# A change to a kernel

A Trainium2 kernel in raw Bass. Each change is traced through the code before it is run; then its result is given, and at the end why.

## The inputs

From the reference program:

~~~python
D_MODEL = 1024
BATCH = 1
SEQ = 256
DEPTH = 2
GRID_W = 64
CTX_LEN = 256
HEAD_DIM = 64
A_HEADS = 4
A_VDIM = 2 * HEAD_DIM
A_WIDTH = A_HEADS * A_VDIM
B_HEADS = 8
B_KV_HEADS = 2
B_REP = B_HEADS // B_KV_HEADS
B_WIDTH = B_HEADS * HEAD_DIM
A_Q_COLS = A_HEADS * 2 * HEAD_DIM
A_K_COLS = A_HEADS * 2 * HEAD_DIM
A_V_COLS = A_WIDTH
B_Q_COLS = B_HEADS * HEAD_DIM
B_K_COLS = B_KV_HEADS * HEAD_DIM
B_V_COLS = B_KV_HEADS * HEAD_DIM
IN_COLS = A_Q_COLS + A_K_COLS + A_V_COLS + B_Q_COLS + B_K_COLS + B_V_COLS
IN_SPLITS = (A_Q_COLS,
             A_Q_COLS + A_K_COLS,
             A_Q_COLS + A_K_COLS + A_V_COLS,
             A_Q_COLS + A_K_COLS + A_V_COLS + B_Q_COLS,
             A_Q_COLS + A_K_COLS + A_V_COLS + B_Q_COLS + B_K_COLS)
MIX_WIDTH = A_WIDTH + B_WIDTH
CONV_WIDTH = 3
MLP_HIDDEN = 4 * D_MODEL
ROPE_THETA = 10000.0
ROPE_FREQS = HEAD_DIM // 4
Q_BLOCK = 128
N_EVEN = (DEPTH + 1) // 2
N_ODD = DEPTH // 2
N_MOD = 6
EPS = 1e-6
DEPTH_2 = 1
def setup_inputs(seed=0):
    out = dict(first_inputs(seed))
    for name, value in second_inputs(seed + 1).items():
        if name != "x":
            out[name + "_2"] = value
    return out
def setup_inputs(seed=0):
    import zlib
    import numpy as np
    out = dict(_drawn_inputs(seed))
    spreads = {}
    factors = {'diff_lambda': 8.0,
     'diff_subln_g': 8.0,
     'q_norm_g': 8.0,
     'k_norm_g': 8.0,
     'conv_b': 8.0,
     'moba_q_gain_2': 5.832,
     'moba_k_gain_2': 4.59,
     'ffn_norm_g_2': 8.0,
     'peer_w_q_2': 3.982,
     'peer_sub_keys_2': 3.956,
     'peer_u_2': 4.364,
     'peer_v_2': 3.966}
    for name, (base, spread) in spreads.items():
        noise = np.random.default_rng([zlib.crc32(name.encode()), seed]).standard_normal(out[name].shape)
        drawn = base * np.exp(spread * noise) if base else spread * noise
        out[name] = __import__('jax').numpy.asarray(drawn.astype(out[name].dtype))
    for name, factor in factors.items():
        out[name] = (out[name] * factor).astype(out[name].dtype)
    return out
~~~

## The kernel

This version passes the check below. Parts that the changes do not touch are left out, as marked.

~~~python
from contextlib import ExitStack, contextmanager
import numpy as np
import concourse.bass as bass
from concourse import mybir
F32 = mybir.dt.float32
F32R = mybir.dt.float32r
U32 = mybir.dt.uint32
ALU = mybir.AluOpType
ACT = mybir.ActivationFunctionType
AX_X = mybir.AxisListType.X
P = 128
T = 256
D = 1024
KC = D // P
# ... lines 15 to 18 left out
LAM_INIT = 0.2
EPS = 1e-6
HEAD = 64
SCALE = HEAD ** -0.5
N_EXP = 128
TOPK = 16
# ... lines 25 to 31 stand in the diff
          ("conv_in", 24), ("conv_out", 8), ("mlp1", 64), ("in2_qk", 16), ("in2_v", 12), ("in2_gates", 24),
          ("ret_out", 8), ("moba_out", 4), ("out2", 8), ("peer_q", 16), ("peer_keys", 2),
          ("peer_u", N_EXP), ("peer_v", N_EXP)]
FIRST_UNIT = {}
N_UNITS = 0
for _name, _n in STAGES:
    FIRST_UNIT[_name] = N_UNITS
    N_UNITS += _n
SPLIT_STAGES = ("mlp0", "conv_in", "mlp1", "in2_qk", "in2_v", "in2_gates", "peer_q", "peer_u", "peer_v")
# ... lines 41 to 50 left out
CONST = {}
N_CONST = 0
for _name, _n in (("ident", P), ("mean_d", P), ("mean_64", P), ("mean_128", P), ("rot_2d", P), ("rot_1d", P),
                  ("iota", P), ("iota16", TOPK), ("cos_2d", T), ("sin_2d", T), ("cos_1d", T), ("sin_1d", T)):
    CONST[_name] = N_CONST
    N_CONST += _n
# ... lines 57 to 62 stand in the diff
    def add(self, k=1):
        self.n += k
        return self.now()
    def now(self):
        return self.n if self.i is None else self.i * self.per + self.n
@contextmanager
def rolled(eng, trips, counts):
    was = {c: c.n for c, _ in counts}
    with eng.Fori(0, trips) as i:
        for c, per in counts:
            c.i, c.per = i, per
        yield i
        for c, per in counts:
            assert c.n - was[c] == per, (c.n, was[c], per)
    for c, per in counts:
        c.i, c.n = None, was[c] + per * trips
def build(nc, stream, x_t, ctx_t, params, consts, decay, lam_in, rel_bias, onehot, dist_mask, bias_rows, out):
    with ExitStack() as ctx:
        at = {}
        def sb(name, shape, dt=F32):
# ... lines 83 to 90 stand in the diff
        ring_hi = sb("ring_hi", [P, RING, UNIT], F32R)
        arena = sb("arena", [P, N_EXP * T])
        late = sb("late", [P, 4096])
        resid = sb("resid", [P, KC, T])
        h = sb("h", [P, KC, T])
        par = sb("par", [P, N_PARAM])
        cst = sb("cst", [P, N_CONST])
# ... lines 98 to 107 stand in the diff
        def const(name, n=P):
            return cst[:, CONST[name]:CONST[name] + n]
        def area(at, *shape):
            size = int(np.prod(shape))
            a = arena[:, at:at + size]
            if len(shape) == 2:
                a = a.rearrange("p (a b) -> p a b", b=shape[1])
            if len(shape) == 3:
                a = a.rearrange("p (a b c) -> p a b c", b=shape[1], c=shape[2])
# ... lines 117 to 129 left out
        h_hi_3 = late_r[:, :].rearrange("p (a b) -> p a b", a=KC)
# ... lines 131 to 159 left out
        act_e = area(0, N_EXP, T)
        QUARTER = 3 * N_EXP * T // 4
        sco = area(QUARTER, 2, 16, P)
        cand = area(QUARTER + 4096, 8, TOPK * TOPK)
        hot = area(QUARTER + 6144, P, TOPK)
        mod_row = late[:, 2048:3072].rearrange("p (b n) -> p b n", b=2)
        bias = late[:, 0:2048].rearrange("p (h k) -> p h k", h=8)
        rowbuf = late[:, 3072:3072 + DIST]
        relb = late[:, 3456:3464]
        lamb = late[:, 3464:3720].rearrange("p (a n) -> p a n", a=4)
# ... lines 170 to 180 stand in the diff
        best_v = late[:, 3584:3712].rearrange("p (h k) -> p h k", h=8)
        best_u = late[:, 3712:3840].bitcast(U32)
# ... lines 183 to 189 stand in the diff
        sc1p = small[:, 104:120].rearrange("p (k c) -> p k c", c=2)
        gs, bs = small[:, 120:128], small[:, 128:136]
# ... lines 192 to 197 stand in the diff
        units_begun = sem("units_begun")
        full = [sem(f"full{b}") for b in range(8)]
        emptied = [sem(f"emptied{b}") for b in range(8)]
        params_in = sem("params_in")
        inputs = sem("inputs")
        bias_in = sem("bias_in")
# ... lines 204 to 229 left out
        mod_cols = sem("mod_cols")
        row_ready = sem("row_ready")
        row_out = sem("row_out")
        dec_in = sem("dec_in")
        block1_done = sem("block1_done")
# ... lines 235 to 248 stand in the diff
            return value if i is None else i * per + value
        def unit_hi(act, u, i=None):
            s = u % RING
            act.wait_ge(landed[s], at_trip(i, 16 * TRIP // RING, 16 * (u // RING + 1)))
            act.activation(ring_hi[:, s, :], ring[:, s, :], ACT.Copy).then_inc(hi_ready, 1)
        def unit_lo(eng, u, i=None):
            s = u % RING
            eng.wait_ge(hi_ready, at_trip(i, TRIP, SPLIT_NO[u]))
            eng.tensor_tensor(ring_lo[:, s, :], ring[:, s, :], ring_hi[:, s, :],
                              ALU.subtract).then_inc(lo_ready[s], 1)
        block = ctx.enter_context(nc.Block())
        @block.tensor
        def _(pe):
            fills = [Count() for _ in range(8)]
            n_h, n_h_lo = Count(), Count()
            n_centred, n_squared, n_summed = Count(), Count(), Count()
            def start_fill(b):
                if fills[b].i is not None:
                    assert fills[b].n > 0
                if fills[b].n:
                    pe.wait_ge(emptied[b], fills[b].now())
# ... lines 270 to 278 left out
            def k_tile(u, rhs, bank, i=None):
                w = unit(u, i)
                start_fill(bank)
                for kc in range(KC):
                    r = rhs(kc)
                    n = r.shape[-1]
# ... lines 285 to 287 left out
                m.then_inc(full[bank], 1)
                fills[bank].add()
            def h_tile(u, h_hi, bank, i=None, first=False):
                w_hi, w_lo = split_unit(u, i)
                start_fill(bank)
                for w, x in ((w_hi, h_hi), (w_hi, h_lo), (w_lo, h_hi)):
                    if first and x is h_lo:
                        pe.wait_ge(h_lo_ready, n_h_lo.now())
                    if w is w_lo:
                        wait_unit_lo(u, i)
                    for kc in range(KC):
                        begin = w is w_hi and x is h_hi and kc == 0
                        m = pe.matmul(ps[:, bank, 0:T], w[:, kc * P:(kc + 1) * P], x[:, kc, :], start=begin,
                                      stop=w is w_lo and kc == KC - 1)
                        if begin:
                            m.then_inc(units_begun, 1)
                m.then_inc(full[bank], 1)
                fills[bank].add()
            def ones_sum(name, src, bank, n):
# ... lines 307 to 310 left out
                m.then_inc(full[bank], 1)
                fills[bank].add()
            def one(bank, lhs, rhs, shape):
                start_fill(bank)
                pe.matmul(shape, lhs, rhs, start=True, stop=True).then_inc(full[bank], 1)
                fills[bank].add()
            def wait_h():
                pe.wait_ge(h_dve, n_h.add())
                pe.wait_ge(h_act, n_h.now())
# ... lines 320 to 324 left out
            def ada_rows(u, i=None, between=None):
                for g in range(2):
# ... lines 327 to 335 left out
                    m.then_inc(full[4 + g], 1)
# ... lines 337 to 339 left out
                for g in range(2):
                    pe.wait_ge(emptied[4 + g], fills[4 + g].now())
# ... lines 342 to 345 left out
                    m.then_inc(full[6 + g], 1)
# ... lines 347 to 350 left out
            def ada_units(m):
# ... lines 352 to 361 left out
                if m % 2 == 1:
                    t.then_inc(full[7], 1)
                    fills[7].add()
            def ada_columns():
                pe.wait_ge(emptied[7], fills[7].now())
# ... lines 367 to 369 left out
                t.then_inc(full[7], 1)
# ... lines 371 to 376 left out
            def projections(src, wide):
# ... lines 378 to 396 left out
                m.then_inc(full[6], 1)
                fills[6].add()
            def v_units(u, n_units, lhs, n_tok):
                for tt in range(n_tok):
                    start_fill(tt)
                for k4 in range(4):
                    w = unit(u + k4)
                    for k2 in range(2):
                        kc = 2 * k4 + k2
                        for tt in range(n_tok):
# ... lines 407 to 410 left out
                            elif kc == KC - 1:
                                m.then_inc(full[tt], 1)
                for tt in range(n_tok):
                    fills[tt].add()
            def h_v_units(u, h_hi):
                for tt in range(2):
                    start_fill(tt)
                for k4 in range(4):
                    w_hi, w_lo = split_unit(u + k4)
                    for w, x in ((w_hi, h_hi), (w_hi, h_lo), (w_lo, h_hi)):
                        if w is w_lo:
                            wait_unit_lo(u + k4)
                        for k2 in range(2):
                            kc = 2 * k4 + k2
                            for tt in range(2):
# ... lines 426 to 431 left out
                                elif w is w_lo and kc == KC - 1:
                                    m.then_inc(full[tt], 1)
# ... lines 434 to 436 left out
            def attention(n_maps, scores, keys_of, at_t, values, between=None):
                for m in range(n_maps + 1):
# ... lines 439 to 442 left out
                    if m >= 1:
# ... lines 444 to 449 left out
                        t.then_inc(full[b], 1)
                        fills[b].add()
                        if k % 2 == 1:
                            pe.wait_ge(emptied[4], fills[4].now())
                            pe.wait_ge(emptied[5], fills[5].now())
# ... lines 455 to 457 left out
            pe.wait_ge(emptied[4], fills[4].now())
            pe.wait_ge(emptied[5], fills[5].now())
# ... lines 460 to 480 left out
            def values_a(hd):
# ... lines 482 to 486 left out
                m.then_inc(full[b], 1)
# ... lines 488 to 495 left out
            def values_b(hd):
# ... lines 497 to 503 left out
                if g == 1:
                    m.then_inc(full[b], 1)
# ... lines 506 to 522 left out
            def mean_half(half, bank, src, ready, count):
# ... lines 524 to 528 left out
                if half == 1:
                    m.then_inc(full[bank], 1)
# ... lines 531 to 539 left out
            def rows_in(u, i, w_hi, w_lo, x_hi, x_lo, x_lo_ready, x_no, first, last):
                for w, x in ((w_hi, x_hi), (w_lo, x_hi), (w_hi, x_lo)):
# ... lines 542 to 546 left out
                    for n in range(KC):
# ... lines 548 to 551 left out
                        elif end and n % 2 == 1:
                            m.then_inc(full[n // 2], 1)
# ... lines 554 to 606 left out
            pe.wait_ge(emptied[4], fills[4].now())
            pe.wait_ge(emptied[5], fills[5].now())
# ... lines 609 to 621 left out
            for hd in range(9):
                if hd < 8:
# ... lines 624 to 627 left out
                    pe.matmul(ps[:, b, T:T + P], zz[r, 4 + hd // 2, P:T], zz[r, hd // 2, P:T],
                              start=True, stop=True).then_inc(full[b], 1)
                    fills[b].add()
                if hd >= 1:
# ... lines 632 to 637 left out
                    pe.matmul(ps[:, b, P:T], rv[:, 1, k * P:(k + 1) * P], sdec[:, k % 2, T:T + P], start=False,
                              stop=True, skip_group_check=True).then_inc(full[b], 1)
# ... lines 640 to 656 left out
            def values_m(hd):
# ... lines 658 to 661 left out
                r = slice(HEAD * g, HEAD * (g + 1))
# ... lines 663 to 666 left out
                if g == 1:
                    m.then_inc(full[b], 1)
# ... lines 669 to 674 left out
            for n in range(4):
                w = unit(FIRST_UNIT["moba_out"] + n)
                for half in range(2):
# ... lines 678 to 684 left out
                    m.then_inc(full[b], 1)
                    fills[b].add()
            mark["moba_out"] = (fills[4].n, fills[5].n)
# ... lines 688 to 691 left out
            with rolled(pe, 2, [(fills[4], 4), (fills[5], 4)]) as i:
                for n in range(8):
                    h_tile(FIRST_UNIT["peer_q"] + n, h_hi_3, 4 + n % 2, i, n == 0)
            pe.wait_ge(emptied[4], fills[4].now())
            pe.wait_ge(emptied[5], fills[5].now())
            for un in range(2):
                w = unit(FIRST_UNIT["peer_keys"] + un)
                for tt in range(2):
                    for g4 in range(2):
                        b = 2 * tt + g4
                        start_fill(b)
                        for q in range(4):
                            hc = 8 * un + 4 * g4 + q
                            m = pe.matmul(ps[:, b, q * P:(q + 1) * P], qp[:, hc, tt * P:(tt + 1) * P],
                                          w[:, (hc % 8) * P:(hc % 8 + 1) * P], start=True, stop=True)
                            if tt == 0 and g4 == 0 and q == 0:
# ... lines 708 to 718 stand in the diff
                for tt in range(2):
# ... lines 720 to 743 stand in the diff
                        m.then_inc(units_begun, 1)
                wait_unit_lo(u, i)
                for n in range(KC):
                    m = pe.matmul(ps[:, n, 0:T], w_lo[:, n * P:(n + 1) * P], e_hi[:, e % 4, :], start=False,
# ... lines 748 to 755 stand in the diff
            with rolled(pe, N_EXP // 8 - 2, []) as i:
                for e in range(8):
                    expert_rows(8 + e, i)
            for e in range(N_EXP - 8, N_EXP):
                expert_rows(e, last=e == N_EXP - 1)
        @block.scalar
        def _(act):
            drains = {4: Count(), 5: Count()}
            steps = Count()
            act.dma_start(par[:, :], params).then_inc(params_in, 16)
            for dst, src in ((relb[0:32, :], rel_bias), (oneh[0:32, :], onehot), (dmask[0:8, :], dist_mask),
                             (lamb, lam_in), (cst[:, :], consts), (resid[:, :, :], x_t), (z, ctx_t)):
                act.dma_start(dst, src).then_inc(inputs, 16)
# ... lines 769 to 774 left out
            act.dma_start(bias_rows, rowbuf[0:8, :].unsqueeze(1).broadcast_to([8, P, DIST])).then_inc(row_out, 16)
            def drain(b, dst, func=ACT.Copy, n=T, **kw):
                act.wait_ge(full[b], drains[b].add())
                act.activation(dst, ps[:, b, 0:n], func, **kw).then_inc(emptied[b], 1)
            with rolled(act, EARLY_ADA // 8, [(drains[4], 1), (drains[5], 1)]):
                for g in range(2):
                    act.wait_ge(full[4 + g], drains[4 + g].add())
                    act.activation(mod_row[0:2, g, :], ps[0:2, 4 + g, :], ACT.Copy).then_inc(emptied[4 + g], 1)
            act.wait_ge(row_out, 16)
            toeplitz = bass.AP(bias_rows.tensor, bias_rows.offset + P - 1, [[DIST - 1, P], [P * DIST, 8], [1, T]])
            act.dma_start(bias, toeplitz).then_inc(bias_in, 16)
            n_norm, n_var, n_act_step = Count(), Count(), Count()
# ... lines 787 to 793 left out
            for kc in range(KC):
                m = act.activation(hcat[:, kc, 0:T], z[:, kc, :], ACT.Identity, scale=sc1p[:, kc, 1:2],
# ... lines 796 to 801 left out
            act.wait_ge(emptied[4], drains[4].now())
# ... lines 803 to 806 left out
            def attention(n_maps, exp_of, evac_of, between=None):
                for m in range(n_maps + 1):
# ... lines 809 to 813 left out
                    if m >= 1:
                        k = m - 1
                        b = 4 + k % 2
                        act.wait_ge(full[b], drains[b].add())
# ... lines 818 to 827 left out
            def evac_ab(k, b):
                hd, qt = divmod(k, 2)
                act.activation(attn_t[:, hd % 2, :, qt * P:(qt + 1) * P],
                               ps[:, b, :].rearrange("p (a b) -> p a b", a=4), ACT.Copy).then_inc(emptied[b], 1)
# ... lines 832 to 836 left out
            for n in range(KC):
                drain(4 + n % 2, branch[:, n, :], ACT.Identity, scale=mod[0][:, G1 + n, 0:1])
# ... lines 839 to 847 left out
            def half_h(scale, bias_, h_hi):
# ... lines 849 to 854 left out
                act.activation(h_hi[:, 4:8, :], h[:, 4:8, :], ACT.Copy).then_inc(h_act, 1)
            def mlp(l):
                u0 = FIRST_UNIT[f"mlp{l}"]
                def hidden(j):
                    b = 4 + j % 2
                    act.wait_ge(full[b], drains[b].add())
                    act.activation(hid[:, j % 2, :], ps[:, b, 0:T], ACT.Relu).then_inc(emptied[b], 1)
                    act.wait_ge(emptied[b], drains[b].now())
                    act.activation(hid2[:, j % 2, :], hid[:, j % 2, :], ACT.Square).then_inc(hid_ready, 1)
                with rolled(act, HID_TILES // 4, [(drains[4], 2), (drains[5], 2)]) as i:
# ... lines 865 to 871 left out
            def split_and_drain(stage, n, dst, func=ACT.Copy, i=None, ahead=True):
                if ahead:
                    unit_hi(act, FIRST_UNIT[stage] + n + 2, i)
                drain(4 + n % 2, dst, func)
# ... lines 876 to 881 left out
            with rolled(act, 2, [(drains[4], 4), (drains[5], 4)]) as i:
                for n in range(8):
                    split_and_drain("conv_in", n, conv_z[:, i * 8 + n, :], i=i)
            for n in range(16, 24):
                split_and_drain("conv_in", n, conv_z[:, n, :], ahead=n < 22)
            for n in range(KC):
                drain(4 + n % 2, branch[:, n, :], ACT.Identity, scale=mod[1][:, G1 + n, 0:1])
# ... lines 889 to 899 left out
            with rolled(act, 2, [(drains[4], 4), (drains[5], 4)]) as i:
                for n in range(8):
                    split_and_drain("in2_qk", n, zz[:, i * 8 + n, :], i=i)
            act.wait_ge(emptied[5], drains[5].now())
            act.activation(sq, zz[:, 8:16, :], ACT.Square).then_inc(squared, 1)
            for n in range(2, 12):
                unit_hi(act, FIRST_UNIT["in2_v"] + n)
            first_hi("in2_gates")
            def gate_drain(n, func=ACT.Copy, bank=None):
                if n < 22:
                    unit_hi(act, FIRST_UNIT["in2_gates"] + n + 2)
# ... lines 911 to 933 left out
            def evac_m(k, b):
                hd, qt = divmod(k, 2)
                nt = qt + 1
                act.activation(m_attn_t[:, hd % 2, 0:nt, qt * P:(qt + 1) * P],
                               ps[:, b, 0:nt * P].rearrange("p (a b) -> p a b", a=nt), ACT.Copy).then_inc(emptied[b], 1)
            attention(16, exp_m, evac_m, lambda m: gate_drain(16 + m // 2, bank=4) if m % 2 == 0 and m < 16 else None)
            for n in range(KC):
                drain(4 + n % 2, y_a[:, n, :])
                if n in (1, 3):
                    c = slice(24 + 4 * (n - 1), 32 + 4 * (n - 1))
# ... lines 944 to 950 left out
            roots(T)
            half_h(param("ffn_g", 0, 8), None, h_hi_3)
            with rolled(act, 1, [(drains[4], 4), (drains[5], 4)]) as i:
                for n in range(8):
                    split_and_drain("peer_q", n, qp[:, i * 8 + n, :], i=i)
# ... lines 956 to 985 stand in the diff
                    expert_hi(8 + e, i, i * 8 + 8 + e)
            for half in range(2):
                c = slice(4 * half, 4 * half + 4)
                act.wait_ge(final, half + 1)
                act.dma_start(out[:, c, :], resid[:, c, :]).then_inc(stored, 16)
            act.wait_ge(stored, 32)
        @block.vector
        def _(dve):
            steps = Count()
            reads = {b: Count() for b in (0, 1, 2, 3, 6, 7)}
            def step(ins):
                ins.then_inc(dve_step, 1)
                steps.add()
            def settle():
                dve.wait_ge(dve_step, steps.now())
            def filled(b):
                dve.wait_ge(full[b], reads[b].add())
            def spread(a, n):
                return a.unsqueeze(1).broadcast_to([P, n, a.shape[-1]])
            n_rstd = Count()
# ... lines 1006 to 1010 left out
            filled(7)
# ... lines 1012 to 1015 left out
            dve.sem_inc(emptied[7], 1)
# ... lines 1017 to 1019 left out
            step(dve.tensor_tensor(nlam, lam2[:, 1:2], lam2[:, 0:1], ALU.subtract))
            settle()
            step(dve.tensor_scalar(nlam, nlam, -LAM_INIT, None, ALU.add))
            def mod_columns(l, bank, at):
                filled(bank)
                dve.tensor_tensor(mod[l][:, bass.ds(at, 4), :], ps[:, bank, 0:8].rearrange("p (a b) -> p a b", b=2),
                                  par[:, bass.ds(PARAM[f"ada_b{l}"] + at, 4)].unsqueeze(2).broadcast_to([P, 4, 2]),
                                  ALU.add).then_inc(emptied[bank], 1)
            with rolled(dve, EARLY_ADA // 8, [(reads[6], 1), (reads[7], 1)]) as i:
                for g in range(2):
                    mod_columns(0, 6 + g, i * 8 + 4 * g)
            def late_columns(row):
                at = EARLY_ADA + 4 * row
                mod_columns(at // ADA_UNITS, 7, at % ADA_UNITS)
# ... lines 1034 to 1036 left out
            dve.wait_ge(emptied[7], reads[7].now())
# ... lines 1038 to 1059 left out
            def variance(b, n=512):
# ... lines 1061 to 1064 left out
                dve.sem_inc(emptied[b], 1)
# ... lines 1066 to 1085 left out
            def norm_bqk(f, inverse):
                dst, g = normed_b[f]
# ... lines 1088 to 1091 left out
            dve.sem_inc(roped, 1)
# ... lines 1093 to 1095 left out
            dve.sem_inc(qk_ready, 1)
# ... lines 1097 to 1119 left out
            def norm_a(m):
                c = 2 * (m % 2)
                dve.wait_ge(exp_ready, n_exp.add(2))
                for i in range(2):
                    dve.sem_inc(emptied[c + i], 1)
# ... lines 1125 to 1141 left out
            def norm_b(m):
                c = m % 4
                dve.wait_ge(exp_ready, n_exp.add())
                dve.sem_inc(emptied[c], 1)
# ... lines 1146 to 1157 left out
            dve.wait_ge(emptied[6], reads[6].n)
            dve.sem_inc(o_ready, 1)
# ... lines 1160 to 1167 left out
            dve.sem_inc(mix_ready, 1)
            late_row()
            late_columns(2 * (ADA_UNITS // 4) - EARLY_ADA // 4 - 1)
            def wait_branch(name):
                dve.wait_ge(emptied[4], mark[name][0])
                dve.wait_ge(emptied[5], mark[name][1])
            def fold(ln, md, sc, sh):
                g, b = param("ln_g", 8 * ln, 8), param("ln_b", 8 * ln, 8)
                dve.wait_ge(h_act, n_hact.now())
# ... lines 1177 to 1184 left out
            def half_h(scale, bias_, h_hi):
# ... lines 1186 to 1197 left out
                dve.tensor_tensor(h_lo[:, 4:8, :], h[:, 4:8, :], h_hi[:, 4:8, :],
                                  ALU.subtract).then_inc(h_lo_ready, 1)
            def centre():
                filled(6)
                for c in (slice(0, 4), slice(4, 8)):
                    dve.tensor_tensor(zc[:, c, :], z[:, c, :], spread(ps[:, 6, 0:T], 4),
                                      ALU.subtract).then_inc(centred, 1)
            n_cent, n_hact, n_h_own = Count(), Count(), Count()
            n_hact.add()
            def layer_norm(to_h):
                centre()
                dve.wait_ge(centred, n_cent.add(2))
                dve.sem_inc(emptied[6], 1)
# ... lines 1211 to 1224 left out
            def mixer_norm(l, name):
                fold(2 * l, l, SC2, SH2)
                for half in range(2):
                    for b in (4, 5):
                        dve.wait_ge(emptied[b], mark[name][b - 4] - 2 * (1 - half))
# ... lines 1230 to 1234 left out
            def mlp_norm(l):
# ... lines 1236 to 1250 left out
                dve.sem_inc(emptied[1], 1)
                dve.sem_inc(emptied[3], 1)
                layer_norm(l == 0)
            n_hid = Count()
            def split_hidden(u0):
                def hidden(j):
                    dve.wait_ge(hid_ready, n_hid.add())
                    dve.tensor_copy(hid_hi[:, j % 2, :], hid2[:, j % 2, :]).then_inc(hid_hi_ready, 1)
                    dve.wait_ge(hid_hi_ready, n_hid.now())
                    dve.tensor_tensor(hid_lo[:, j % 2, :], hid2[:, j % 2, :], hid_hi[:, j % 2, :],
                                      ALU.subtract).then_inc(hid_lo_ready, 1)
# ... lines 1262 to 1274 left out
            dve.wait_ge(emptied[4], mark["conv_gb"][0] - 4)
            dve.wait_ge(emptied[5], mark["conv_gb"][1] - 4)
# ... lines 1277 to 1304 left out
            for v in range(3):
                for tt in range(2):
                    dst = rv[:, tt, 512 * v:512 * (v + 1)] if v < 2 else mv[:, tt, :]
                    filled(tt)
                    dve.tensor_copy(dst, ps[:, tt, :]).then_inc(emptied[tt], 1)
            flat_z = zz.rearrange("p a b -> p (a b)")
            def norm_mqk(f, inverse):
                dst = flat_z[:, 2048 + 512 * f:2048 + 512 * (f + 1)]
# ... lines 1313 to 1317 left out
            dve.sem_inc(qk_ready, 1)
# ... lines 1319 to 1323 left out
            for hd in range(8):
# ... lines 1325 to 1328 left out
                dve.sem_inc(emptied[b], 1)
# ... lines 1330 to 1332 left out
            dve.wait_ge(emptied[7], reads[7].n)
            dve.sem_inc(o_ready, 1)
            flat_r, flat_c = ret.rearrange("p a b -> p (a b)"), zc.rearrange("p a b -> p (a b)")
            for f in range(4):
                filled(6 + f % 2)
                c = slice(512 * f, 512 * (f + 1))
                dve.tensor_tensor(flat_c[:, c], flat_r[:, c], ps[:, 6 + f % 2, :], ALU.subtract).then_inc(
                    emptied[6 + f % 2], 1)
            dve.wait_ge(emptied[7], reads[7].n)
            dve.sem_inc(centred, 1)
            n_cent.add()
            wait_branch("gates")
# ... lines 1345 to 1352 left out
            dve.sem_inc(mix_ready, 1)
            dve.wait_ge(bias_in, 16)
            def max_m(m):
# ... lines 1356 to 1360 left out
                dve.wait_ge(emptied[m % 4], reads[m % 4].n)
# ... lines 1362 to 1371 left out
            def values_m(hd):
# ... lines 1373 to 1375 left out
                filled(6 + jt % 2)
# ... lines 1377 to 1379 left out
            dve.wait_ge(emptied[7], reads[7].n)
            dve.sem_inc(mix_ready, 1)
# ... lines 1382 to 1387 left out
            for half in range(2):
                for b in (4, 5):
                    dve.wait_ge(emptied[b], mark["out2"][b - 4] - 2 * (1 - half))
                c = slice(4 * half, 4 * half + 4)
                dve.tensor_tensor(resid[:, c, :], resid[:, c, :], branch[:, c, :], ALU.add).then_inc(block1_done, 1)
            rms_norm("ffn_g", h_hi_3)
            for un in range(2):
                for tt in range(2):
                    for g4 in range(2):
                        b = 2 * tt + g4
                        filled(b)
# ... lines 1399 to 1401 left out
            for b in range(4):
                dve.wait_ge(emptied[b], reads[b].n)
# ... lines 1404 to 1419 left out
            v16 = top_v.rearrange("p h c k -> p (h c) k")
            i16 = top_i.rearrange("p h c k -> p (h c) k")
            bu = best_u.rearrange("p (h k) -> p h k", h=8)
            hot4 = hot.rearrange("p (h k) a -> p h k a", h=8)
            cand4 = cand.rearrange("p h (a b) -> p h a b", a=TOPK)
# ... lines 1425 to 1433 stand in the diff
                    step(dve.tensor_scalar(pick_u, best_u, by, None, op))
                    settle()
                    step(dve.tensor_copy(pick, pick_u))
                    settle()
# ... lines 1438 to 1445 stand in the diff
                gates = found[tt][:, 2, :].rearrange("p (h k) -> p h k", h=8)
                step(dve.tensor_tensor(gates, best_v, best_v[:, :, 0:1].broadcast_to([P, 8, TOPK]), ALU.subtract))
            settle()
            dve.sem_inc(topk_done, 1)
            for tt in range(2):
                gates = found[tt][:, 2, :].rearrange("p (h k) -> p h k", h=8)
                dve.wait_ge(gate_exp, 2 + tt + 1)
                step(dve.tensor_reduce(exps, gates, AX_X, ALU.add))
                settle()
                step(dve.reciprocal(exps, exps))
                settle()
# ... lines 1457 to 1501 stand in the diff
                    expert_lo(8 + e, i, i * 8 + 8 + e)
            for half in range(2):
                c = slice(4 * half, 4 * half + 4)
                for b in range(4 * half, 4 * half + 4):
                    if b in (4, 5):
                        dve.wait_ge(full[b], mark["experts"][b - 4])
                    else:
                        filled(b)
# ... lines 1510 to 1513 left out
        def _(pool):
            def units_lo(stage, trips, which=range(TRIP)):
                with pool.Fori(0, trips) as i:
                    for n in which:
                        unit_lo(pool, FIRST_UNIT[stage] + n, i)
            odd = range(1, TRIP, 2)
            unit_lo(pool, FIRST_UNIT["mlp0"])
            units_lo("mlp0", 8, odd)
            units_lo("conv_in", 3)
            unit_lo(pool, FIRST_UNIT["mlp1"])
            units_lo("mlp1", 8, odd)
            units_lo("in2_qk", 6)
            for n in range(20, 24):
# ... lines 1527 to 1543 stand in the diff
            def load(v, s):
                sp.dma_start(ring[:, s, :], stream[v]).then_inc(landed[s], 16)
            for s in range(RING):
                load(s, s)
            with sp.Fori(1, N_UNITS // RING) as r:
                for s in range(RING):
# ... lines 1550 to 1554 left out
def _constants():
    c = np.zeros((P, N_CONST), np.float32)
    def put(name, a):
        c[:, CONST[name]:CONST[name] + a.shape[1]] = a
    put("ident", np.eye(P))
    put("mean_d", np.full((P, P), 1.0 / D))
    put("mean_64", np.kron(np.eye(2), np.full((HEAD, HEAD), 1.0 / HEAD)))
    put("mean_128", np.full((P, P), 1.0 / P))
    f = np.arange(HEAD)
    def rotation(half):
        r = np.zeros((HEAD, HEAD))
        first = f % (2 * half) < half
        r[f[first], f[first] + half] = -1.0
        r[f[~first], f[~first] - half] = 1.0
# ... lines 1569 to 1571 left out
    put("iota", np.tile(np.arange(P), (P, 1)))
    put("iota16", np.tile(np.arange(TOPK), (P, 1)))
# ... lines 1574 to 1578 left out
    put("cos_2d", np.tile(np.cos(ang), (2, 1)))
# ... lines 1580 to 1583 left out
    put("cos_1d", np.tile(np.cos(ang), (2, 1)))
# ... lines 1585 to 1643 left out
def kernel(**inputs):
# ... lines 1645 to 1649 left out
    at = 0
# ... lines 1651 to 1671 left out
~~~

## The check

Each version is built for the chip and then run in the instruction-level simulator with its race detector on. The run must end, and the outputs must be finite and agree with the reference within bounds. A version can fail by a data race, a semaphore race, a deadlock, NaN or inf, wrong values, a read of memory that it has not written, or a refusal by the build. The simulator fills memory that was never written with NaN and refuses most reads of bytes that still belong to an earlier tile.

## Change 1, to the kernel above

~~~diff
--- before.py
+++ after.py
@@ -25,7 +25,9 @@
 HID_TILES = 4 * D // P
 MASKED = -1e30
 TAKEN = -3.0e38
-POOL_TOKENS = (2, 2, 2, 2)
+FIRST_GATED = 44
+GROUPS = T // 4
+GATED_UNITS = N_EXP - FIRST_GATED
 ADA_UNITS = 48
 EARLY_ADA = 40
 STAGES = [("ada0", EARLY_ADA), ("attn_in", 18), ("ada_late", 2 * ADA_UNITS - EARLY_ADA), ("attn_out", 8), ("mlp0", 64),
@@ -57,6 +59,10 @@
 DIST = 384
 DEC = 384
 SH1, SC1, G1, SH2, SC2, G2 = range(0, 48, 8)
+def groups_before(k):
+    return range(-(-4 * k // 5), min(GROUPS, -(-4 * (k + 1) // 5)))
+def tokens_gated(k):
+    return 4 * min(GROUPS, -(-4 * (k + 1) // 5))
 class Count:
     def __init__(self):
         self.n, self.i, self.per = 0, None, 0
@@ -83,8 +89,8 @@
             t = ctx.enter_context(nc.sbuf_tensor(name, shape, dt))
             at[name] = nc.sbuf_base - 4 * int(np.prod(shape[1:]))
             return t
-        def rounded(name, like, shape):
-            return nc.alloc_sbuf_tensor_at(name, shape, F32R, offset=at[like])
+        def rounded(name, like, shape, skip=0):
+            return nc.alloc_sbuf_tensor_at(name, shape, F32R, offset=at[like] + 4 * skip)
         def sem(name):
             return ctx.enter_context(nc.semaphore(name))
         ring = sb("ring", [P, RING, UNIT])
@@ -98,10 +104,17 @@
         mod = [sb(f"mod{l}", [P, 48, 2]) for l in range(2)]
         cact = sb("cact", [P, KC, 2])
         small = sb("small", [P, 160])
+        gate_hi = sb("gate_hi", [P, T])
+        gate_lo = sb("gate_lo", [P, T])
         ring_lo = rounded("ring_lo", "ring", [P, RING, UNIT])
         arena_r = rounded("arena_r", "arena", [P, 21504])
         late_r = rounded("late_r", "late", [P, 2048])
         h_lo = rounded("h_lo", "h", [P, KC, T])
+        gate_hi_r = rounded("gate_hi_r", "gate_hi", [P, T])
+        e_pair = rounded("e_pair", "late", [P, 4, 2 * T], 2048)
+        hot1_hi = [rounded("hot1_hi_a", "late", [P, 4, P], 2048), rounded("hot1_hi_b", "cst", [P, 4, P], CONST["cos_2d"])]
+        hot1_lo = [rounded("hot1_lo_a", "late", [P, 4, P], 2560), rounded("hot1_lo_b", "cst", [P, 4, P], CONST["cos_1d"])]
+        hot2 = [rounded("hot2_a", "late", [P, 4, P], 3072), rounded("hot2_b", "cst", [P, 4, P], CONST["mean_64"])]
         def param(name, k=0, n=1):
             a = PARAM[name] + k
             return par[:, a:a + n]
@@ -170,11 +183,8 @@
         lamw = late[:, 3720:3848].rearrange("p (a n) -> p a n", a=2)
         dmask = late[:, 2048:2048 + DIST]
         oneh = late[:, 2432:2432 + DIST]
-        e_pair = late_r[:, :].rearrange("p (s n) -> p s n", s=4)
         e_hi, e_lo = e_pair[:, :, 0:T], e_pair[:, :, T:2 * T]
-        i1_t, i2_t, gate_t = late[:, 0:256], late[:, 256:512], late[:, 512:768]
-        hot1 = late[:, 768:2816].rearrange("p (b t n) -> p b t n", b=4, t=4)
-        hot2 = h[:, :, :].rearrange("p a (c n) -> p (a c) n", n=P).rearrange("p (b t) n -> p b t n", b=4)
+        i1_t, i2_t = late[:, 3584:3840], late[:, 3840:4096]
         top_v = late[:, 2816:3072].rearrange("p (h c k) -> p h c k", h=8, c=2)
         top_i = late[:, 3072:3328].rearrange("p (h c k) -> p h c k", h=8, c=2)
         top_iu = late[:, 3328:3584].bitcast(U32).rearrange("p (h k) -> p h k", h=16)
@@ -183,7 +193,6 @@
         pick_u = late[:, 3840:3968].bitcast(U32)
         pick = late[:, 3968:4096]
         found = [cst[:, CONST["cos_2d"] + 384 * i:CONST["cos_2d"] + 384 * (i + 1)].rearrange("p (a n) -> p a n", a=3) for i in range(2)]
-        i2_now = cst[:, CONST["cos_2d"] + 768:CONST["cos_2d"] + 784].rearrange("p (b t) -> p b t", b=4)
         nmax, sums, inv = small[:, 0:32], small[:, 32:64], small[:, 64:96]
         lam2, nlam, gsub = small[:, 96:98], small[:, 98:99], small[:, 99:100]
         mqg = small[:, 100:101]
@@ -192,6 +201,7 @@
         ga_, ba_ = small[:, 136:144], small[:, 144:152]
         exps = small[:, 152:160]
         ps = ctx.enter_context(nc.psum_tensor("ps", [P, 8, 512], F32))
+        iota_ps = ps[:, 7, T:T + P]
         landed = [sem(f"landed{s}") for s in range(RING)]
         hi_ready = sem("hi_ready")
         lo_ready = [sem(f"lo_ready{s}") for s in range(RING)]
@@ -235,14 +245,11 @@
         sdec_ready = sem("sdec_ready")
         topk_done = sem("topk_done")
         half_found = sem("half_found")
-        hot1_ready = sem("hot1_ready")
-        hot2_ready = sem("hot2_ready")
-        plain_ready = sem("plain_ready")
-        gated = sem("gated")
+        iota_ready = sem("iota_ready")
+        hot_ready = sem("hot_ready")
+        unit_gated = sem("unit_gated")
         final = sem("final")
         stored = sem("stored")
-        pool_step = sem("pool_step")
-        i2_copied = sem("i2_copied")
         gate_exp = sem("gate_exp")
         mark = {}
         def at_trip(i, per, value):
@@ -708,11 +715,13 @@
                                 m.then_inc(units_begun, 1)
                         m.then_inc(full[b], 1)
                         fills[b].add()
-            with rolled(pe, N_EXP // 8, [(fills[4], 4), (fills[5], 4)]) as i:
+            def peer_u_tile(n, i=None):
+                h_tile(FIRST_UNIT["peer_u"] + n, h_hi_3, 4 + n % 2, i)
+            with rolled(pe, FIRST_GATED // 8, [(fills[4], 4), (fills[5], 4)]) as i:
                 for n in range(8):
-                    h_tile(FIRST_UNIT["peer_u"] + n, h_hi_3, 4 + n % 2, i)
-            mark["peer_u"] = (fills[4].n, fills[5].n)
-            mark["hot"] = [fills[b].n for b in range(4)]
+                    peer_u_tile(n, i)
+            for n in range(FIRST_GATED // 8 * 8, FIRST_GATED - 2):
+                peer_u_tile(n)
             pe.wait_ge(half_found, 2)
             for a in range(3):
                 start_fill(6 + a % 2)
@@ -720,24 +729,34 @@
                     m = pe.transpose(ps[:, 6 + a % 2, tt * P:(tt + 1) * P], found[tt][:, a, :], const("ident"))
                 m.then_inc(full[6 + a % 2], 1)
                 fills[6 + a % 2].add()
-            n_hot = Count()
-            with rolled(pe, T // 16, [(fills[b], 1) for b in range(4)] + [(n_hot, 4)]) as i:
-                for b in range(4):
-                    pe.wait_ge(hot1_ready, n_hot.add())
-                    pe.wait_ge(hot2_ready, n_hot.now())
-                    start_fill(b)
-                    for t in range(4):
-                        m = pe.matmul(ps[:, b, t * P:(t + 1) * P], hot1[:, b, t, :], hot2[:, b, t, :],
-                                      start=True, stop=True)
-                    m.then_inc(full[b], 1)
-                    fills[b].add()
-            pe.wait_ge(gated, 1)
+            for n in range(FIRST_GATED - 2, FIRST_GATED):
+                peer_u_tile(n)
+            mark["ungated"] = (fills[4].n, fills[5].n)
+            def token_gates(g):
+                b = g % 4
+                pe.wait_ge(hot_ready, g + 1)
+                start_fill(b)
+                for t in range(4):
+                    pe.matmul(ps[:, b, t * P:(t + 1) * P], hot1_hi[g % 2][:, t, :], hot2[g % 2][:, t, :],
+                              start=True, stop=False)
+                    m = pe.matmul(ps[:, b, t * P:(t + 1) * P], hot1_lo[g % 2][:, t, :], hot2[g % 2][:, t, :],
+                                  start=False, stop=True)
+                m.then_inc(full[b], 1)
+                fills[b].add()
+            for k in range(GATED_UNITS):
+                for g in groups_before(k):
+                    token_gates(g)
+                peer_u_tile(FIRST_GATED + k)
             def expert_rows(e, i=None, first=False, last=False):
                 u = FIRST_UNIT["peer_v"] + e
                 w_hi, w_lo = split_unit(u, i)
                 pe.wait_ge(e_hi_ready, at_trip(i, TRIP, e + 1))
                 pe.wait_ge(e_lo_ready, at_trip(i, TRIP, e + 1))
                 for n in range(KC):
+                    if first:
+                        if n == 6:
+                            pe.wait_ge(unit_gated, GATED_UNITS)
+                        start_fill(n)
                     m = pe.matmul(ps[:, n, :], w_hi[:, n * P:(n + 1) * P], e_pair[:, e % 4, :], start=first,
                                   stop=False, skip_group_check=True)
                     if n == 0:
@@ -748,8 +767,6 @@
                                   stop=last, skip_group_check=True)
                     if last:
                         m.then_inc(full[n], 1)
-            for b in range(8):
-                start_fill(b)
             mark["experts"] = (fills[4].n + 1, fills[5].n + 1)
             for e in range(8):
                 expert_rows(e, first=e == 0)
@@ -956,30 +973,35 @@
             for n in range(8, 16):
                 split_and_drain("peer_q", n, qp[:, n, :], ahead=n < 14)
             first_hi("peer_u")
-            with rolled(act, 12, [(drains[4], 4), (drains[5], 4)]) as i:
+            with rolled(act, FIRST_GATED // 8, [(drains[4], 4), (drains[5], 4)]) as i:
                 for n in range(8):
                     split_and_drain("peer_u", n, act_e[:, i * 8 + n, :], ACT.Gelu, i=i)
             act.wait_ge(topk_done, 1)
             for tt in range(2):
                 act.activation(found[tt][:, 2, :], found[tt][:, 2, :], ACT.Exp).then_inc(gate_exp, 1)
-            with rolled(act, 4, [(drains[4], 4), (drains[5], 4)]) as i:
-                for n in range(8):
-                    split_and_drain("peer_u", 96 + n, act_e[:, i * 8 + 96 + n, :], ACT.Gelu, i=i)
-            unit_hi(act, FIRST_UNIT["peer_v"] + 2)
-            act.wait_ge(topk_done, 2)
-            with act.Fori(0, T // 16) as i:
-                for b in range(4):
-                    act.wait_ge(plain_ready, i * 4 + (b + 1))
-                    for t in range(4):
-                        m = act.activation(hot1[:, b, t, :], hot1[:, b, t, :], ACT.Copy,
-                                           scale=gate_t[:, bass.ds(i * 16 + 4 * b + t, 1)])
-                    m.then_inc(hot1_ready, 1)
-            act.wait_ge(gated, 1)
+            for n in range(FIRST_GATED // 8 * 8, FIRST_GATED):
+                split_and_drain("peer_u", n, act_e[:, n, :], ACT.Gelu)
             def expert_hi(e, i=None, row=None):
                 if e >= 3:
                     unit_hi(act, FIRST_UNIT["peer_v"] + e, i)
                 act.activation(e_hi[:, e % 4, :], act_e[:, e if row is None else row, :], ACT.Copy).then_inc(e_hi_ready, 1)
-            for e in range(8):
+            for k in range(GATED_UNITS):
+                n = FIRST_GATED + k
+                b = 4 + n % 2
+                t = tokens_gated(k)
+                unit_hi(act, FIRST_UNIT["peer_u"] + n + 2)
+                act.wait_ge(full[b], drains[b].add())
+                if k >= 2:
+                    act.wait_ge(unit_gated, k - 1)
+                m = act.activation(ps[:, 6 + k % 2, 0:t], ps[:, b, 0:t], ACT.Gelu)
+                if t < T:
+                    m = act.activation(act_e[:, n, t:T], ps[:, b, t:T], ACT.Gelu)
+                m.then_inc(emptied[b], 1)
+                if k >= GATED_UNITS - 3:
+                    expert_hi(k - (GATED_UNITS - 3))
+            unit_hi(act, FIRST_UNIT["peer_v"] + 2)
+            act.wait_ge(unit_gated, GATED_UNITS)
+            for e in range(3, 8):
                 expert_hi(e)
             with rolled(act, N_EXP // 8 - 1, []) as i:
                 for e in range(8):
@@ -1425,9 +1447,8 @@
             for tt in range(2):
                 top16(lambda r: v16[:, r, :], lambda r: top_iu[:, r, :], lambda r: sco[:, tt, r, :], 16)
                 step(dve.tensor_copy(i16, top_iu))
-                for hd in range(8):
-                    step(dve.tensor_tensor(cand4[:, hd], top_v[:, hd, 0, :].unsqueeze(2).broadcast_to([P, TOPK, TOPK]),
-                                           top_v[:, hd, 1, :].unsqueeze(1).broadcast_to([P, TOPK, TOPK]), ALU.add))
+                step(dve.tensor_tensor(cand4, top_v[:, :, 0, :].unsqueeze(3).broadcast_to([P, 8, TOPK, TOPK]),
+                                       top_v[:, :, 1, :].unsqueeze(2).broadcast_to([P, 8, TOPK, TOPK]), ALU.add))
                 settle()
                 top16(lambda r: best_v[:, r, :], lambda r: bu[:, r, :], lambda r: cand[:, r, :], 8)
                 for c, (op, by) in enumerate(((ALU.logical_shift_right, 4), (ALU.bitwise_and, 15))):
@@ -1438,8 +1459,8 @@
                     step(dve.tensor_tensor(hot, pick.unsqueeze(2).broadcast_to([P, P, TOPK]),
                                            spread(const("iota16", TOPK), P), ALU.is_equal))
                     settle()
-                    for hd in range(8):
-                        step(dve.tensor_tensor(hot4[:, hd], hot4[:, hd], spread(top_i[:, hd, c, :], TOPK), ALU.mult))
+                    step(dve.tensor_tensor(hot4, hot4, top_i[:, :, c, :].unsqueeze(2).broadcast_to([P, 8, TOPK, TOPK]),
+                                           ALU.mult))
                     settle()
                     step(dve.tensor_reduce(found[tt][:, c, :], hot, AX_X, ALU.add))
                     settle()
@@ -1457,45 +1478,59 @@
                 dve.tensor_tensor(gates, gates, exps.unsqueeze(2).broadcast_to([P, 8, TOPK]),
                                   ALU.mult).then_inc(half_found, 1)
                 dve.wait_ge(half_found, tt + 1)
-            for a, dst in enumerate((i1_t, i2_t, gate_t)):
-                filled(6 + a % 2)
-                m = dve.tensor_copy(dst, ps[:, 6 + a % 2, 0:T])
-                m.then_inc(emptied[6 + a % 2], 1)
-            for b in (6, 7):
-                dve.wait_ge(emptied[b], reads[b].n)
-            dve.sem_inc(topk_done, 1)
-            def one_hots(b, t0):
-                k = POOL_TOKENS[b]
-                dve.tensor_tensor(hot2[:, b, k:4, :], spread(const("iota"), 4 - k),
-                                  i2_t[:, bass.ds(t0 + k, 4 - k)].unsqueeze(2).broadcast_to([P, 4 - k, P]), ALU.is_equal)
-                dve.tensor_tensor(hot1[:, b], spread(const("iota"), 4),
-                                  i1_t[:, bass.ds(t0, 4)].unsqueeze(2).broadcast_to([P, 4, P]),
-                                  ALU.is_equal).then_inc(plain_ready, 1)
-            def gate(b, t0):
+            for a, dst in enumerate((i1_t, i2_t)):
+                filled(6 + a)
+                dve.tensor_copy(dst, ps[:, 6 + a, 0:T]).then_inc(emptied[6 + a], 1)
+            filled(6)
+            step(dve.tensor_copy(gate_hi_r[:, :], ps[:, 6, 0:T]))
+            settle()
+            dve.tensor_tensor(gate_lo[:, :], ps[:, 6, 0:T], gate_hi[:, :], ALU.subtract).then_inc(emptied[6], 1)
+            dve.wait_ge(emptied[7], reads[7].n)
+            dve.tensor_copy(iota_ps, const("iota")).then_inc(iota_ready, 1)
+            dve.wait_ge(iota_ready, 1)
+            dve.wait_ge(emptied[6], reads[6].n)
+            def one_hots(g):
+                for t in range(4):
+                    c = slice(4 * g + t, 4 * g + t + 1)
+                    dve.tensor_scalar(hot2[g % 2][:, t, :], iota_ps, i2_t[:, c], None, ALU.is_equal)
+                    dve.tensor_scalar(hot1_hi[g % 2][:, t, :], iota_ps, i1_t[:, c], gate_hi[:, c], ALU.is_equal, ALU.mult)
+                    m = dve.tensor_scalar(hot1_lo[g % 2][:, t, :], iota_ps, i1_t[:, c], gate_lo[:, c], ALU.is_equal,
+                                          ALU.mult)
+                m.then_inc(hot_ready, 1)
+            def gate_tokens(g, units):
+                b = g % 4
                 filled(b)
-                a = act_e[:, :, bass.ds(t0, 4)]
-                dve.tensor_tensor(a, a, ps[:, b, :].rearrange("p (t e) -> p e t", t=4), ALU.mult).then_inc(emptied[b], 1)
-            dve.wait_ge(emptied[4], mark["peer_u"][0])
-            dve.wait_ge(emptied[5], mark["peer_u"][1])
-            for b in range(3):
-                one_hots(b, 4 * b)
-            with rolled(dve, T // 16 - 1, [(reads[b], 1) for b in range(4)]) as i:
-                for b in range(4):
-                    one_hots((b + 3) % 4, i * 16 + 4 * (b + 3))
-                    gate(b, i * 16 + 4 * b)
-            one_hots(3, T - 4)
-            for b in range(4):
-                gate(b, T - 16 + 4 * b)
-            for b in range(4):
-                dve.wait_ge(emptied[b], reads[b].n)
-            dve.sem_inc(gated, 1)
+                gates = ps[:, b, :].rearrange("p (t e) -> p e t", t=4)
+                a = act_e[:, :, 4 * g:4 * g + 4]
+                dve.tensor_tensor(a[:, 0:units], a[:, 0:units], gates[:, 0:units], ALU.mult)
+                dve.tensor_copy(a[:, units:N_EXP], gates[:, units:N_EXP]).then_inc(emptied[b], 1)
+            n_u = [Count(), Count()]
+            n_u[0].n, n_u[1].n = mark["ungated"]
+            def gate_unit(k):
+                n = FIRST_GATED + k
+                t = tokens_gated(k)
+                dve.wait_ge(emptied[4 + n % 2], n_u[n % 2].add())
+                dve.tensor_tensor(act_e[:, n, 0:t], ps[:, 6 + k % 2, 0:t], act_e[:, n, 0:t],
+                                  ALU.mult).then_inc(unit_gated, 1)
+            for g in range(2):
+                one_hots(g)
+            for b in (4, 5):
+                dve.wait_ge(emptied[b], n_u[b - 4].n)
             def expert_lo(e, i=None, row=None):
                 dve.wait_ge(e_hi_ready, at_trip(i, TRIP, e + 1))
                 dve.tensor_tensor(e_lo[:, e % 4, :], act_e[:, e if row is None else row, :], e_hi[:, e % 4, :],
                                   ALU.subtract).then_inc(e_lo_ready, 1)
                 if e % 2 == 0:
                     unit_lo(dve, FIRST_UNIT["peer_v"] + e, i)
-            for e in range(8):
+            for k in range(GATED_UNITS):
+                for g in groups_before(k):
+                    gate_tokens(g, FIRST_GATED + k)
+                    if g + 2 < GROUPS:
+                        one_hots(g + 2)
+                gate_unit(k)
+                if k >= GATED_UNITS - 3:
+                    expert_lo(k - (GATED_UNITS - 3))
+            for e in range(3, 8):
                 expert_lo(e)
             with rolled(dve, N_EXP // 8 - 1, []) as i:
                 for e in range(8):
@@ -1527,17 +1562,6 @@
                 unit_lo(pool, FIRST_UNIT["in2_gates"] + n)
             units_lo("peer_q", 2)
             units_lo("peer_u", 16)
-            pool.wait_ge(topk_done, 2)
-            with pool.Fori(0, T // 16) as i:
-                for b in range(4):
-                    pool.wait_ge(full[b], i + mark["hot"][b])
-                    pool.tensor_copy(i2_now[:, b, :], i2_t[:, bass.ds(i * 16 + 4 * b, 4)]).then_inc(pool_step, 1)
-                    pool.wait_ge(pool_step, i * 4 + (1 + b))
-                    pool.sem_inc(i2_copied, 1)
-                    for t in range(POOL_TOKENS[b]):
-                        m = pool.tensor_scalar(hot2[:, b, t, :], const("iota"), i2_now[:, b, t:t + 1], None,
-                                               ALU.is_equal)
-                    m.then_inc(hot2_ready, 1)
             units_lo("peer_v", 16, odd)
         @block.sync
         def _(sp):
~~~

### Trace

1. The diff, hunk by hunk.
- Constants: `POOL_TOKENS` goes; `FIRST_GATED = 44`, `GROUPS = 64`, `GATED_UNITS = 84` arrive.
- Helpers `groups_before(k)` and `tokens_gated(k)` arrive; `rounded` gains `skip`.
- New SBUF: `gate_hi`, `gate_lo`, and aliases `e_pair`, `hot1_hi`, `hot1_lo`, `hot2` over `late` and `cst`.
- `i1_t`, `i2_t` move to `late` 3584..4095; `i2_now` goes.
- `iota_ps` is bank 7, columns 256..383.
- Semaphores: `iota_ready`, `hot_ready`, `unit_gated` replace six old ones.
- PE: peer_u tiles interleave with `token_gates`; the first expert fills banks lazily.
- ACT: Gelu goes into banks 6/7 and the tail of `act_e`.
- DVE: wider top-k operations, `one_hots`, `gate_tokens`, `gate_unit`.
- Pool: its one-hot loop goes.

2. Group arithmetic. k=0: ceil(0)=0 to ceil(0.8)=1, so group 0 and t=4. k=1: group 1, t=8. k=5: 4 to ceil(4.8)=5, group 4, t=20. k=4: ceil(3.2)=4 to 4, no group, t=16. k=77: ceil(61.6)=62 to 63, group 62, t=252. k=78: group 63, t=256. k=79 to 83: none. All 64 groups are produced, in the same order on PE and DVE. `FIRST_GATED // 8 * 8` is 40: five rolled trips of 8, then 40, 41, then 42, 43, then 84 units, 128 in all.

3. Do the aliases collide? Slot a: hi 2048..2559, lo 2560..3071, hot2 3072..3583. `i1_t` and `i2_t` lie above it, on the old `best_v`, `pick` bytes, whose printed uses end in `settle()`. Slot b covers both `found` tiles and the `mean_64`..`rot_1d` tables. The `found` tiles are read by the transposes, and DVE takes `filled(6)` for the third before any `one_hots`. `h_hi_3` keeps `late` 0..2047, untouched. `const("iota")` starts at 768, just past the 256..767 of slot b's `hot2`. Closed by addresses and that wait.

4. Is a hot slot overwritten while PE reads it? `one_hots(g + 2)` follows `gate_tokens(g)`, whose `filled(b)` needs PE's last matmul of group g. The last inc of each `one_hots` is `hot_ready` g+1, which PE awaits. Bank b = g%4 is refilled only after `emptied[b]` of group g-4. Closed. In each 128-column block the hi matmul starts and the lo matmul adds; the next block's start clears bits, not the finished data.

5. Can the expert handover hang? At k=81 DVE runs `expert_lo(0)`, and `unit_lo` needs peer_v 0's high half. ACT issues that at k=82, as n+2 = 128, before any wait on `unit_gated`; its wait at k=82 is for 81, which DVE reached at k=80. At k=83 ACT needs 82, given by `gate_unit(81)`, which precedes `expert_lo(0)`. Peer_v 2's high half comes before the wait for 84. No cycle in the printed lines.

6. Is `e_pair` early over slot a? ACT writes slot 0 at k=81, after `wait_ge(unit_gated, 80)`, hence after `gate_unit(79)`, itself behind group 63's `filled`. Slot 3 holds `i1_t`/`i2_t`, and expert 3 is written only after 84. That closes it.

7. Does ACT's tail write clash with DVE? At k, ACT writes `act_e[:, n, t:T]`. DVE's `gate_tokens` for trips up to k copies only tokens below t in row n. In trip k+1 it multiplies row n, after `gate_unit(k)` took ACT's `emptied`. Closed.

8. Who orders `iota_ps` against ACT's bank 7 writes? At k=1 ACT runs `act.activation(ps[:, 6 + k % 2, 0:t], ...)`: bank 7, columns 0..7. It waits only for `full[5]`, which PE gives after group 1, so `hot_ready` has reached 2. That much happens before the DVE loop begins. DVE meanwhile runs `gate_tokens(0)` and `one_hots(2)`, twelve reads of bank 7 columns 256..383. For k=3 ACT asks `unit_gated` of 2, which leaves DVE free to be in trip 2 or 3 running `one_hots(4)` or `one_hots(5)`. No semaphore holds either side. The bytes are disjoint, but the Trainium skill's PSUM page states that ScalarE and VectorE in one bank and quadrant collide even on disjoint columns. This is an open bank conflict, recurring at odd k through the run.

9. Who orders `gate_tokens` before `gate_unit` on DVE itself? In trip k `dve.tensor_copy(a[:, units:N_EXP], ...)` writes row n = 44+k for tokens 4g..4g+3, signalling `emptied[b]`, b in 0..3. `gate_unit(k)` then reads `act_e[:, n, 0:t]`, t = 4(g+1), those very bytes. Its only wait is `dve.wait_ge(emptied[4 + n % 2], ...)`, ACT's signal.

10. Could that wait imply the copy transitively? ACT's signal follows PE's tile k, which follows `token_gates(g)`, which waits for `hot_ready` g+1 from `one_hots(g)`. That lies after `gate_tokens(g-2)`, not after `gate_tokens(g)`. ACT's own `unit_gated` wait reaches only `gate_unit(k-2)`. So the copy of group g is not covered.

11. Does something in between help? For g=0, `one_hots(2)` puts twelve operations between. For g=62 (k=77) and g=63 (k=78) `if g + 2 < GROUPS` is false, so `gate_unit` comes straight after the copy. At k=78, units = 122: the copy writes 6 rows by 4 tokens, and row 122 is read next. The VectorE page of the Trainium skill says the drain does not make a same-engine read after write safe without a semaphore. The kernel elsewhere waits on its own signals: `settle()`, `dve.wait_ge(hid_hi_ready, n_hid.now())`, `dve.wait_ge(iota_ready, 1)`. Here none stands.

12. Remaining places. `gate_hi` is written through `gate_hi_r` and settled before `gate_lo` reads it. `i1_t`, `i2_t`, `gate_lo` are covered by waits on `emptied[7]` and `emptied[6]`. The two pointer scalars share fp32. `expert_rows` waits for `unit_gated` 84 before touching banks 6 and 7, and `start_fill` covers the others. New SBUF is two 1 KiB tiles; the total cannot be formed here. The widened `cand4` and `hot4` operands have three free dims.

13. Weighing. Liveness, slot reuse and values hold on the printed lines. Two unordered pairs remain: the bank 7 reads beside ACT's writes, and the copy of row n followed by its read on DVE with no wait on `emptied[b]`. The second is present in program order on every schedule, first at k=0. Both are unordered memory accesses, so the expected failure is a reported data race rather than a wrong result.

Verdict before the run: it fails with a data race (chance of passing: 22 in 100).

### Result

The version read memory that it had not written, or went out of bounds.

~~~text
RuntimeError: Attempt to read data for sbuf tensor gate_hi (id: 18) accessed memory that's potentially conflicting with
  - gate_hi_r_53 (line 93, 
~~~

## Trying a fix

The message refuses a read of `gate_hi` (id 18) because its bytes conflict with `gate_hi_r_53`; line 93, in the cut text, belongs to that alias, the allocation in `rounded`. `tensor_copy(gate_hi_r[:, :], ps[:, 6, 0:T])` writes the alias, and after `settle()` the subtraction reads `gate_hi`. The wait orders the accesses, but the bytes still belong to `gate_hi_r`. `one_hots` would read `gate_hi` likewise. The change added this pair. The repair can write `gate_hi` under its own name with rounded values. Rounding into an alias of `gate_lo`, copying to `gate_hi`, then overwriting `gate_lo` does so without new space; pointer scalars stay F32. The printed hot tiles and `e_pair` are read through their writing tensors. The separate missing wait of steps 9 to 11 is closed too.

~~~diff
--- before.py
+++ after.py
@@ -111,5 +111,5 @@
         late_r = rounded("late_r", "late", [P, 2048])
         h_lo = rounded("h_lo", "h", [P, KC, T])
-        gate_hi_r = rounded("gate_hi_r", "gate_hi", [P, T])
+        gate_hi_r = rounded("gate_hi_r", "gate_lo", [P, T])
         e_pair = rounded("e_pair", "late", [P, 4, 2 * T], 2048)
         hot1_hi = [rounded("hot1_hi_a", "late", [P, 4, P], 2048), rounded("hot1_hi_b", "cst", [P, 4, P], CONST["cos_2d"])]
@@ -1485,4 +1485,6 @@
             step(dve.tensor_copy(gate_hi_r[:, :], ps[:, 6, 0:T]))
             settle()
+            step(dve.tensor_copy(gate_hi[:, :], gate_hi_r[:, :]))
+            settle()
             dve.tensor_tensor(gate_lo[:, :], ps[:, 6, 0:T], gate_hi[:, :], ALU.subtract).then_inc(emptied[6], 1)
             dve.wait_ge(emptied[7], reads[7].n)
@@ -1528,4 +1530,5 @@
                     if g + 2 < GROUPS:
                         one_hots(g + 2)
+                    dve.wait_ge(emptied[g % 4], reads[g % 4].n)
                 gate_unit(k)
                 if k >= GATED_UNITS - 3:
~~~

Every read of `gate_hi` and `gate_lo` now follows a write under the same name, and `settle()` separates the rounded copy's read from the overwrite by `gate_lo`. No space is added. Two more `dve_step` increments are counted by `step`. The new wait on `emptied[g % 4]` needs only DVE's own finished copy, so it closes no cycle. Later faults may have been hidden, notably ACT's bank 7 writes beside the `iota_ps` reads, which remain unordered. Chance of passing: 70 in 100.

The patched version failed with a data race.

~~~text
PsumBankConflict: PSUM bank conflict (core 0): Activation WRITE(ps) and the earlier DVE READ(ps) both use PSUM bank 7, partitions 0-31, and nothing orders them: the earlier instruction is DVE instruction #1054 and engine Activation is only synchronized with DVE instructions through #1029. Two engines may not access one 2048-byte PSUM bank within the same 32-partition quadrant at the same time, reads included and whether or not their bytes overlap (here partitions 0-127 on DVE and 0-127 on Activation): the bank is one single-ported RAM per partition and the hardware does not arbitrate. On trn2 the NEFF runs to completion and NRT reports TRAINIUM_NC_ERROR_TYPE_PSUM_COLLISION (NRT_EXEC_COMPLETED_WITH_ERR, code 1004), a colliding read can return corrupted data and a colliding Activation or DVE write is mostly dropped; measured for every pairing of a PE write, an Activation read or write and a DVE read or write in one block, clean across quadrants and across banks. Order the two with a semaphore wait, or put them on different banks. (neuron-cc's scheduler fences such pairs, in a pass conc
~~~

### A second try, on top of the first

The run no longer reports the `gate_hi` refusal; a second fault, found in step 8, now shows. ACT writes PSUM bank 7 after a DVE read there, instruction #1054, but is synchronized with DVE only through #1029. At odd k, ACT puts its Gelu into `ps[:, 6 + k % 2, 0:t]`, while each `one_hots` reads `iota_ps`, columns 256 to 383 of bank 7, twelve times. ACT's wait for `unit_gated` k - 1 covers `gate_unit(k - 2)`, leaving later DVE reads free; disjoint columns do not help. The change put the iota there. Gates occupy banks 0 to 3, unit tiles 4 and 5, and Gelu 6 and 7, so no bank is free. `const("iota")` at columns 768 to 895, just beyond slot b's `hot2`, supplies the same values without PSUM. The copy and its semaphore become unnecessary.

~~~diff
--- before.py
+++ after.py
@@ -202,5 +202,4 @@
         exps = small[:, 152:160]
         ps = ctx.enter_context(nc.psum_tensor("ps", [P, 8, 512], F32))
-        iota_ps = ps[:, 7, T:T + P]
         landed = [sem(f"landed{s}") for s in range(RING)]
         hi_ready = sem("hi_ready")
@@ -246,5 +245,4 @@
         topk_done = sem("topk_done")
         half_found = sem("half_found")
-        iota_ready = sem("iota_ready")
         hot_ready = sem("hot_ready")
         unit_gated = sem("unit_gated")
@@ -1489,13 +1487,11 @@
             dve.tensor_tensor(gate_lo[:, :], ps[:, 6, 0:T], gate_hi[:, :], ALU.subtract).then_inc(emptied[6], 1)
             dve.wait_ge(emptied[7], reads[7].n)
-            dve.tensor_copy(iota_ps, const("iota")).then_inc(iota_ready, 1)
-            dve.wait_ge(iota_ready, 1)
             dve.wait_ge(emptied[6], reads[6].n)
             def one_hots(g):
                 for t in range(4):
                     c = slice(4 * g + t, 4 * g + t + 1)
-                    dve.tensor_scalar(hot2[g % 2][:, t, :], iota_ps, i2_t[:, c], None, ALU.is_equal)
-                    dve.tensor_scalar(hot1_hi[g % 2][:, t, :], iota_ps, i1_t[:, c], gate_hi[:, c], ALU.is_equal, ALU.mult)
-                    m = dve.tensor_scalar(hot1_lo[g % 2][:, t, :], iota_ps, i1_t[:, c], gate_lo[:, c], ALU.is_equal,
+                    dve.tensor_scalar(hot2[g % 2][:, t, :], const("iota"), i2_t[:, c], None, ALU.is_equal)
+                    dve.tensor_scalar(hot1_hi[g % 2][:, t, :], const("iota"), i1_t[:, c], gate_hi[:, c], ALU.is_equal, ALU.mult)
+                    m = dve.tensor_scalar(hot1_lo[g % 2][:, t, :], const("iota"), i1_t[:, c], gate_lo[:, c], ALU.is_equal,
                                           ALU.mult)
                 m.then_inc(hot_ready, 1)
~~~

The hot loops no longer touch bank 7, so its only accesses beside the gated units are ACT's Gelu writes and DVE's `gate_unit` reads. ACT's write at k waits for `gate_unit(k - 2)`, the previous reader of that bank. The first writes follow `full` signals behind `hot_ready`, after DVE's transposed copies. The iota columns are overwritten by no printed alias. The remaining risk is another fault in the expert handover or in left-out lines. Chance of passing: 84 in 100.

The patched version passed the check.

The pass confirms the bank 7 cure: the hot loops read `const("iota")`, giving up only the PSUM iota. That try adds no wait. The added wait on `emptied[g % 4]` was in both tries, so no run shows its need. The first forecast's "Two more `dve_step` increments" is false: one `step` was added. The patched version was not run on a chip.

## Why change 1 failed

The check refuses a read of bytes that still belong to an earlier tile; here they belonged to `gate_hi_r`, which wrote them, and were read as `gate_hi`; the PSUM rule in step 8 decides the second fault. Before the change neither arose: `gate_t` was a slice of `late`, the iota was read from `cst`, and the Gelu drains wrote `act_e`, not PSUM.

On a chip the refused read would be harmless (not run): both names start at the same address with 4-byte elements, and `settle()` orders the copy before the subtract. The bank conflict would not be.

The trace in hindsight. Step 12 stopped short: "`gate_hi` is written through `gate_hi_r` and settled before `gate_lo` reads it" is true of the order, but the step never asked whether the check lets bytes written under one name be read under the other. Step 13 therefore went wrong in counting only the two unordered pairs as what remained. Step 3 likewise closed the aliases by address; the hot slots are safe because they are written and read under one name.

Step 8 holds on the bank conflict, which the second run reported. Its "through the run" reaches too far: the last `one_hots` runs in DVE's trip 76, and ACT at k=79 waits for `gate_unit(77)`, so the last odd k exposed is 77. Steps 9 to 11 were never put to the race detector, since the first run stopped earlier and both tries held the added wait. The VectorE rule that step 11 cites supports that hazard for a chip only where `gate_unit` comes straight after the copy, for g=62 and g=63. Step 13 expected a data race first, although the `gate_hi` read comes earlier in DVE's program.

To carry over. When a change lays a second tensor name over a buffer, list for each read the name that last wrote those bytes. A wait that orders write before read does not satisfy a checker that tracks bytes by name. When two engines use one PSUM bank, look for the order between them by bank and 32-partition quadrant, not by column.
